# A change to a kernel

A Trainium2 kernel in raw Bass. Each change is traced through the code before it is run; then its result is given, and at the end why.

## The inputs

From the reference program:

~~~python
D_MODEL = 1024
BATCH = 1
SEQ = 256
DEPTH = 2
HEAD_DIM = 64
ROT_DIM = HEAD_DIM // 4
ROPE_THETA = 500000.0
Q_BLOCK = 128
NEG = -1e30
EPS = 1e-6
NSA_HEADS = 8
NSA_GROUPS = 2
NSA_REP = NSA_HEADS // NSA_GROUPS
CMP_LEN = 32
CMP_STRIDE = 16
CMP_HIDDEN = 256
SEL_LEN = 64
SEL_BLOCKS = 16
WINDOW = 512
DSA_HEADS = 8
IDX_HEADS = 8
IDX_DIM = 64
DSA_TOPK = 256
PEER_HEADS = 8
PEER_QDIM = 256
N_KEYS = 128
N_EXPERTS = N_KEYS * N_KEYS
PEER_HALF_TOPK = 16
PEER_TOPK = 16
PEER_TOKEN_BLOCK = 128
PLE_DIM = 256
MIX_A = NSA_HEADS * HEAD_DIM
MIX_B = DSA_HEADS * HEAD_DIM
IN_SIZES = (
    MIX_A,
    6 * NSA_GROUPS * HEAD_DIM,
    3 * NSA_HEADS,
    MIX_B,
    2 * HEAD_DIM,
    IDX_HEADS * IDX_DIM,
    IDX_DIM,
    IDX_HEADS,
    2 * D_MODEL,
)
IN_COLS = sum(IN_SIZES)
kernel_name = 'hybrid_nsa_dsa_peer_ple'
_drawn_inputs = setup_inputs
def setup_inputs(seed: int = 0) -> dict:
    key = jax.random.key(seed)
    ks = jax.random.split(key, 24)
    f32 = jnp.float32
    L = DEPTH
    def nrm(k, shape, scale):
        return jax.random.normal(k, shape, f32) * scale
    def gain(k, shape):
        return 1.0 + 0.05 * jax.random.normal(k, shape, f32)
    offset = jax.random.randint(ks[2], (BATCH, 1), 0, 1024, dtype=jnp.int32)
    positions = offset + jnp.arange(SEQ, dtype=jnp.int32)[None, :]
    return {
        'x': nrm(ks[0], (BATCH, SEQ, D_MODEL), 1.0),
        'p': nrm(ks[1], (DEPTH, BATCH, SEQ, PLE_DIM), 1.0),
        'positions': positions,
        'attn_norm': gain(ks[3], (L, D_MODEL)),
        'w_in': nrm(ks[4], (L, D_MODEL, IN_COLS), D_MODEL ** -0.5),
        'nsa_qk_gain': gain(ks[5], (L, 4, HEAD_DIM)),
        'cmp_pos': nrm(ks[6], (L, 2, CMP_LEN, HEAD_DIM), 0.1),
        'cmp_w1': nrm(ks[7], (L, 2, CMP_LEN * HEAD_DIM, CMP_HIDDEN), (CMP_LEN * HEAD_DIM) ** -0.5),
        'cmp_w2': nrm(ks[8], (L, 2, CMP_HIDDEN, HEAD_DIM), CMP_HIDDEN ** -0.5),
        'dsa_qk_gain': gain(ks[9], (L, 2, HEAD_DIM)),
        'w_branch_a': nrm(ks[10], (L, MIX_A, D_MODEL), MIX_A ** -0.5),
        'w_branch_b': nrm(ks[11], (L, MIX_B, D_MODEL), MIX_B ** -0.5),
        'w_out': nrm(ks[12], (L, D_MODEL, D_MODEL), 0.5 * D_MODEL ** -0.5),
        'ffn_norm': gain(ks[13], (L, D_MODEL)),
        'peer_wq': nrm(ks[14], (L, D_MODEL, PEER_HEADS * PEER_QDIM), D_MODEL ** -0.5),
        'peer_sub_keys': nrm(ks[15], (L, 2, N_KEYS, PEER_QDIM // 2), (PEER_QDIM // 2) ** -0.5),
        'peer_u': nrm(ks[16], (L, N_EXPERTS, D_MODEL), D_MODEL ** -0.5),
        'peer_v': nrm(ks[17], (L, N_EXPERTS, D_MODEL), PEER_HEADS ** -0.5),
        'ple_w': nrm(ks[18], (L, PLE_DIM, D_MODEL), PLE_DIM ** -0.5),
        'ple_gate_w': nrm(ks[19], (L, D_MODEL, D_MODEL), D_MODEL ** -0.5),
        'ple_norm': gain(ks[20], (L, D_MODEL)),
    }
def setup_inputs(seed=0):
    import zlib
    import numpy as np
    out = dict(_drawn_inputs(seed))
    spreads = {}
    factors = {'nsa_qk_gain': 3.166, 'dsa_qk_gain': 2.887}
    for name, (base, spread) in spreads.items():
        noise = np.random.default_rng([zlib.crc32(name.encode()), seed]).standard_normal(out[name].shape)
        drawn = base * np.exp(spread * noise) if base else spread * noise
        out[name] = jnp.asarray(drawn.astype(out[name].dtype))
    for name, factor in factors.items():
        out[name] = (out[name] * factor).astype(out[name].dtype)
    return out
~~~

## The kernel

This version passes the check below. Parts that the changes do not touch are left out, as marked.

~~~python
from contextlib import ExitStack
import concourse.bass as bass
from concourse import mybir
F32 = mybir.dt.float32
F32R = mybir.dt.float32r
BF16 = mybir.dt.bfloat16
I32 = mybir.dt.int32
U32 = mybir.dt.uint32
ALU = mybir.AluOpType
ACT = mybir.ActivationFunctionType
AX = mybir.AxisListType
P = 128
DEPTH, SEQ, D = 2, 256, 1024
NT = SEQ // P
NK = D // P
HD = 64
HEADS = 8
ROT2 = HD // 8
EPS = 1e-6
NEG = -1e30
GONE = -3e38
SCALE = HD ** -0.5
CMP_STRIDE, CMP_LEN, NCMP = 16, 32, 15
CP = 16
TOPK_ROUNDS = 64 // 8
PICKS = 16
NKEYS = 128
PLE = 256
C_NQ, C_KS, C_KW, C_DQ, C_KB, C_IQ, C_IK = 0, 512, 640, 768, 1280, 1344, 1856
C_VS, C_VW, C_CK, C_CV, C_VB, C_NG, C_IW = 1920, 2048, 2176, 2304, 2432, 2496, 2520
ROW = 2528
ROPE_SLOTS, NORM_SLOTS = 30, 21
ROW_BLOCKS = [(b * 512, min(512, ROW - b * 512)) for b in range((ROW + 511) // 512)]
BLK = 1024
B_ROW = 0
B_GATE = B_ROW + 4 * len(ROW_BLOCKS)
B_W1 = B_GATE + 16
B_BR = B_W1 + 8
B_OUT = B_BR + 8
B_WQ = B_OUT + 8
B_EXP = B_WQ + 16
NCHUNK = 128
B_PLEW = B_EXP + 2 * NCHUNK
B_PLEG = B_PLEW + 2
RING = 2
PAIRS = -(-(B_PLEG + 8) // 2)
PAIRS += -PAIRS % RING
ACT_HOTS = (1, 1)
BODY = 2
Q_GA, Q_GF, Q_GAIN, Q_CGAIN = 0, 8, 16, 16 + NORM_SLOTS * HD
Q_POS = Q_CGAIN + HD
Q_W2 = Q_POS + 32
Q_SUB = Q_W2 + 4 * HD
Q_END = Q_SUB + 2 * NKEYS
Q_PT = Q_END
Q_PLEN = Q_PT + 2 * SEQ
NPARAM = Q_PLEN + D
T_NQ, T_DQ, T_IQ, T_KS, T_KW, T_KB, T_IK = 0, 4, 8, 12, 14, 16, 17
T_SRC = [c + 128 * j for c in (C_NQ, C_DQ, C_IQ) for j in range(4)]
ITEMS = [(b, t, hf) for b in range(3) for t in range(NT) for hf in range(2)]
def build(nc, x_in, stream, params, positions, inv_freq, out):
    ctx = ExitStack()
    with ctx:
        def sb(name, shape, dt=F32):
            return ctx.enter_context(nc.sbuf_tensor(name, shape, dt))
        layer_sems = []
        def sem(name, cleared=True):
            s = ctx.enter_context(nc.semaphore(name))
            if cleared:
                layer_sems.append(s)
            return s
        ps = ctx.enter_context(nc.psum_tensor("ps", [P, 8, 512], F32))
        x = sb("x", [P, NT, D])
        hT = sb("hT", [P, NK, SEQ])
        hs = sb("hs", [P, 2, NK * SEQ], F32R)
        split = sb("split", [P, 2, 2, 2, BLK], F32R)
        wgt = sb("wgt", [P, 2, 2, SEQ], F32R)
        ring = sb("ring", [P, RING, 2, BLK])
        pT = sb("pT", [P, 2 * SEQ])
        ident = sb("ident", [P, P])
        iota = sb("iota", [P, P])
        causal = sb("causal", [P, SEQ])
        cmask = sb("cmask", [P, NT, CP])
# ... lines 84 to 97 left out
        G = big[:, :].rearrange("p (t i) -> p t i", t=SEQ)
        used = [0]
        def carve(n, *dims, **kw):
            a = big[:, used[0]:used[0] + n]
            used[0] += n
            assert used[0] <= SEQ * NKEYS
            return a.rearrange(*dims, **kw) if dims else a
# ... lines 105 to 110 left out
        Z = carve(2 * 16 * 2 * CP, "p (v j g n) -> p v j g n", v=2, j=16, g=2)
# ... lines 112 to 114 left out
        vcblk = carve(HEADS * HD, "p (h d) -> p h d", h=HEADS)
        kc = carve(HD)
        kcT = carve(2 * CP)
        relu = carve(HEADS * SEQ, "p (h s) -> p h s", h=HEADS)
        score = carve(NT * SEQ, "p (t s) -> p t s", t=NT)
        dmask = carve(NT * SEQ, "p (t s) -> p t s", t=NT)
        over = used[0]
        cdup = carve(NT * 4 * P, "p (t s c) -> p t s c", t=NT, s=4)
# ... lines 123 to 127 left out
        pc = carve(NT * P, "p (t c) -> p t c", t=NT)
# ... lines 129 to 145 left out
        which = carve(2 * NT * 128, "p (v t h k) -> p v t h k", v=2, t=NT, h=HEADS)
        whichf = carve(2 * NT * 128, "p (v t h k) -> p v t h k", v=2, t=NT, h=HEADS)
        picks = carve(3 * NT * 128, "p (v t h k) -> p v t h k", v=3, t=NT, h=HEADS)
        expo = carve(NT * 128, "p (t h k) -> p t h k", t=NT, h=HEADS)
# ... lines 150 to 163 left out
        sg = small[:, 92:140].rearrange("p (t s) -> p t s", t=NT)
# ... lines 165 to 170 left out
        csum = small[:, 352:368].rearrange("p (t h) -> p t h", t=NT)
        ccoef = small[:, 368:384].rearrange("p (t h) -> p t h", t=NT)
# ... lines 173 to 178 left out
        def bank(b, lo=0, hi=512):
            return ps[:, b, lo:hi]
# ... lines 181 to 186 left out
        pair_free = sem("pair_free", False)
# ... lines 188 to 198 left out
        row_ps = sem("row_ps")
        row_ready = sem("row_ready")
        mg_ps = sem("mg_ps")
        mg_ready = sem("mg_ready")
        cdup_ready = sem("cdup_ready")
        sg_ready = sem("sg_ready")
# ... lines 205 to 207 left out
        cmp_ps = sem("cmp_ps")
# ... lines 209 to 213 left out
        relu_ready = sem("relu_ready")
# ... lines 215 to 217 left out
        cs_exp = sem("cs_exp")
        pc_ready = sem("pc_ready")
        pcT_ps = sem("pcT_ps")
        pcT_ready = sem("pcT_ready")
        oc_ps = sem("oc_ps")
# ... lines 223 to 228 left out
        y_added = sem("y_added")
# ... lines 230 to 239 left out
        gexp_in = sem("gexp_in")
        gexp_out = sem("gexp_out")
# ... lines 242 to 246 left out
        g_ready = sem("g_ready")
        hs_ready = sem("hs_ready")
        hi_ready = sem("hi_ready")
        lo_ready = sem("lo_ready")
        plen_in = sem("plen_in")
        act_ps = sem("act_ps")
        act_ready = sem("act_ready")
# ... lines 254 to 259 left out
        ENGINES = 4
        block = ctx.enter_context(nc.Block())
        @block.sync
        def _(sp):
# ... lines 264 to 266 left out
            for s in range(RING):
                sp.dma_start(ring[:, s, :, :], stream[s]).then_inc(pair_full[s], 16)
            with sp.Fori(1, DEPTH * PAIRS // RING) as turn:
                for s in range(RING):
                    need = sp.snap(turn * RING + (s + 1 - RING))
                    src = sp.snap(turn * RING + s)
                    sp.wait_ge(pair_free, need)
                    sp.dma_start(ring[:, s, :, :],
                                 stream[bass.ds(src, 1)].rearrange("o p b c -> p (o b) c")).then_inc(pair_full[s], 16)
# ... lines 276 to 279 left out
        def _(g):
# ... lines 281 to 302 left out
            with g.Fori(0, DEPTH) as layer:
                for n, v in enumerate(rms_steps):
                    g.wait_ge(rms_in, n + 1)
                    flat = v if len(v.shape) == 2 else v.rearrange("p a b -> p (a b)")
                    g.tensor_tensor(flat, flat, minus_half[0:v.shape[0], 0:flat.shape[1]], ALU.pow).then_inc(rms_out, 1)
                g.drain().then_inc(layer_done, 1)
                g.wait_ge(layer_done, layer * ENGINES + ENGINES)
                g.sem_inc(layer_over, 1)
                for s in layer_sems:
# ... lines 312 to 314 left out
        def _(a):
# ... lines 316 to 320 left out
            def norm_squares():
                for t in range(NT):
                    a.activation(junk, x[:, t, :], ACT.Square, accum_out=ss[:, t:t + 1])
                    a.drain()
                a.drain().then_inc(squares, 1)
            def norm_hT(m, b0, gain):
                for j in range(4):
                    a.wait_ge(xT_ps, 4 * m + j + 1)
                    for k in (2 * j, 2 * j + 1):
                        src = bank(b0 + j, (k % 2) * SEQ, (k % 2 + 1) * SEQ)
                        ins = a.activation(hT[:, k, :], src, ACT.Copy,
                                           scale=1.0 if gain is None else par[:, gain + k:gain + k + 1])
                    ins.then_inc(hT_ready, 1)
            with a.Fori(0, DEPTH) as layer:
# ... lines 335 to 355 left out
                a.activation(hidT[:, :, :], bank(2, 0, 64).rearrange("p (f c) -> p f c", f=2),
                             ACT.Gelu_apprx_tanh).then_inc(hid_ready, 1)
                a.wait_ge(cmp_ps, 3)
                for half in range(2):
                    ins = a.activation(hidv[:, half, :].rearrange("p (g r n) -> p g r n", g=2, r=4),
# ... lines 361 to 363 left out
                for n in range(9):
                    a.wait_ge(qk_ps, n + 1)
                    a.activation(qkT[:, 2 * n:2 * n + 2, :], bank(4 + n % 4).rearrange("p (s t) -> p s t", s=2),
                                 ACT.Copy).then_inc(qk_ready, 1)
                for t in range(NT):
                    keys = (t + 1) * P
# ... lines 370 to 373 left out
                    for j in range(HEADS // per):
                        ins = a.activation(relu[:, j * per:(j + 1) * per, 0:keys],
                                           bank(2 * t + j).rearrange("p (h s) -> p h s", h=per), ACT.Relu, scale=SCALE)
                    ins.then_inc(relu_ready, 1)
                for t in range(NT):
                    a.wait_ge(cs_sub, t + 1)
                    a.activation(pc[:, t, :], pc[:, t, :], ACT.Exp, scale=SCALE).then_inc(cs_exp, 1)
                a.wait_ge(pcT_ps, 1)
                a.activation(relu[:, 0:1, :], bank(6, 0, 256).rearrange("p (h s) -> p h s", h=1),
                             ACT.Copy).then_inc(pcT_ready, 1)
                def exps(i):
                    _, t, _ = ITEMS[i]
                    a.wait_ge(sm_ready, i + 1)
                    if i >= 2:
                        a.wait_ge(pT_ps, i - 1)
                    for h in range(4):
                        ins = a.activation(prob[:, i % 2, h, 0:(t + 1) * P], sm[:, i % 2, h, 0:(t + 1) * P], ACT.Exp,
                                           scale=SCALE, bias=nmax[:, i, h:h + 1], accum_out=sums[:, i, h:h + 1])
                    a.drain().then_inc(prob_ready, 1)
                def copies(i):
                    _, t, _ = ITEMS[i]
                    a.wait_ge(pT_ps, i + 1)
                    if i >= 2:
                        a.wait_ge(o_ps, i - 1)
                    for b in range(t + 1):
                        ins = a.activation(probT[:, i % 2, b, :], bank(4 + b), ACT.Copy)
                    ins.then_inc(pT_ready, 1)
                for i in range(len(ITEMS)):
                    exps(i)
                    if i:
                        copies(i - 1)
                copies(len(ITEMS) - 1)
                for n in range(4):
                    a.wait_ge(yT_ps, n + 1)
                    a.activation(yT[:, n // 2, 2 * (n % 2):2 * (n % 2) + 2, :],
                                 bank(n).rearrange("p (k t) -> p k t", k=2), ACT.Copy).then_inc(yT_ready, 1)
                a.wait_ge(xn_ready, 2)
                norm_squares()
                norm_hT(1, 4, Q_GF)
                a.drain()
                a.activation(hs[:, 0, :], hT[:, :, :].rearrange("p k t -> p (k t)"), ACT.Copy).then_inc(hs_ready, 1)
                for n in range(8):
                    a.wait_ge(q_ps, n + 1)
                    a.activation(qPT[:, 2 * n:2 * n + 2, :], bank(n % 2).rearrange("p (c t) -> p c t", c=2),
                                 ACT.Copy).then_inc(q_ready, 1)
                    if n % 2:
                        for t in range(NT):
                            a.wait_ge(ks_ps, (n // 2) * 2 + t + 1)
                            a.activation(keyscore[:, t, 2 * n - 2:2 * n + 2, :],
                                         bank(2 + t).rearrange("p (c n) -> p c n", c=4), ACT.Copy).then_inc(ks_ready, 1)
                first_pair = B_EXP // 2
                turns = PAIRS // RING * 16
                def round_block(slot, blk):
                    a.activation(split[:, slot, blk, 0, :], ring[:, slot, blk, :], ACT.Copy).then_inc(hi_ready, 1)
                def gelu(j, acts, weights):
                    a.wait_ge(act_ps, acts)
                    a.wait_ge(wgt_ready, weights)
                    a.activation(act[:, j % 2, :], bank(4 + j % 2, 0, SEQ), ACT.Gelu_apprx_tanh).then_inc(act_ready, 1)
                for p, blks in ((first_pair, (0, 1)), (first_pair + 1, (0,))):
                    a.wait_ge(pair_full[p % RING], layer * turns + 16 * (p // RING + 1))
                    if p > first_pair:
                        a.wait_ge(gexp_in, 1)
                        a.activation(expo[:, :, :, :], expo[:, :, :, :], ACT.Exp).then_inc(gexp_out, 1)
                    for blk in blks:
                        round_block(p % RING, blk)
                a.wait_ge(pickT_ps, 1)
                a.activation(pickT[:, 0:2, :], bank(6).rearrange("p (v t) -> p v t", v=2), ACT.Copy).then_inc(pickT_ready, 1)
                a.activation(neg2[:, :], bank(6, SEQ, 2 * SEQ), ACT.Copy, scale=-1.0)
                a.activation(pickT[:, 2, :], bank(7, 0, SEQ), ACT.Copy).then_inc(pickT_ready, 1)
                a.drain()
                a.sem_inc(g_ready, 2)
                def hots(b, step, token):
                    a.wait_ge(g_ps, step + 1)
                    for j in range(4 - ACT_HOTS[b], 4):
                        a.activation(onehot2[:, b, j, :], iota[:, :], ACT.Abs, bias=neg2[:, token(j)])
                    a.drain()
                    for j in range(4 - ACT_HOTS[b], 4):
                        ins = a.activation(onehot2[:, b, j, :], onehot2[:, b, j, :], ACT.Relu, scale=-2.0,
                                           bias=pickT[:, 2, token(j)])
                    ins.then_inc(act_hot_ready, 1)
                def table(b, step, at):
                    a.wait_ge(g_ps, step + 3)
                    a.activation(big[:, at], bank(6 + b), ACT.Copy).then_inc(g_ready, 1)
                hots(0, 0, lambda j: slice(j, j + 1))
                with a.Fori(0, SEQ // 8 - 1) as i:
# ... lines 459 to 497 left out
        def _(v):
# ... lines 499 to 528 left out
            def rsqrt_mean(step, src, n):
                v.tensor_scalar(rms_steps[step], src, 1.0 / n, EPS, ALU.mult, ALU.add).then_inc(rms_in, 1)
                v.wait_ge(rms_out, step + 1)
            def norm_x(m):
                v.wait_ge(squares, m + 1)
                rsqrt_mean((0, 3, 5)[m], ss[:, :], D)
                for t in range(NT):
                    ins = v.tensor_scalar(xn[:, t, :], x[:, t, :], rstd[:, t:t + 1], None, ALU.mult)
                ins.then_inc(xn_ready, 1)
# ... lines 538 to 555 left out
            with v.Fori(0, DEPTH) as layer:
# ... lines 557 to 623 left out
                v.drain().then_inc(kc_ready, 1)
                v.wait_ge(cmp_ps, 5)
                v.tensor_copy(kcT, bank(3, 128, 128 + 2 * CP)).then_inc(kcT_ready, 1)
                for t in range(NT):
                    keys = (t + 1) * P
                    sc = score[:, t, 0:keys]
                    cm = causal[:, SEQ - keys:SEQ]
                    v.wait_ge(relu_ready, t + 1)
                    for h in range(HEADS):
                        v.scalar_tensor_tensor(sc, relu[:, h % 2 * 4 + h // 2, 0:keys], iwb[:, t, h:h + 1], cm if h == 0 else sc,
                                               ALU.mult, ALU.add)
                        v.drain()
                    v.drain().then_inc(relu_used, 1)
                for r in range(TOPK_ROUNDS):
                    for t in range(NT):
                        v.max(top8[:, t, :], score[:, t, 0:(t + 1) * P])
                    v.drain()
                    for t in range(NT):
                        v.match_replace(score[:, t, 0:(t + 1) * P], top8[:, t, :], score[:, t, 0:(t + 1) * P], GONE)
                    v.drain()
                for t in range(NT):
                    keys = (t + 1) * P
                    v.tensor_scalar(dmask[:, t, 0:keys], score[:, t, 0:keys], 0.5 * GONE, NEG, ALU.is_gt, ALU.mult)
                v.drain()
                for t in range(NT):
                    keys = (t + 1) * P
                    v.tensor_tensor(dmask[:, t, 0:keys], dmask[:, t, 0:keys], causal[:, SEQ - keys:SEQ], ALU.add)
                v.drain()
                v.wait_ge(cs_ps, 1)
                for t in range(NT):
                    pcv = pc[:, t, :].rearrange("p (h n) -> p h n", h=HEADS)
# ... lines 655 to 660 left out
                    v.drain()
                    v.tensor_tensor(pcv, pcv, cmax[:, t, :].unsqueeze(2).broadcast_to([P, HEADS, CP]), ALU.subtract)
                    v.drain().then_inc(cs_sub, 1)
                for t in range(NT):
                    pcv = pc[:, t, :].rearrange("p (h n) -> p h n", h=HEADS)
                    v.wait_ge(cs_exp, t + 1)
                    v.tensor_reduce(csum[:, t, :], pcv, AX.X, ALU.add)
                    v.drain()
                    v.reciprocal(ccoef[:, t, :], csum[:, t, :])
                    v.tensor_tensor(pcv, pcv, cmask[:, t, :].unsqueeze(1).broadcast_to([P, HEADS, CP]), ALU.mult)
                    v.drain()
                v.wait_ge(sg_ready, 1)
                v.tensor_tensor(ccoef[:, :, :], ccoef[:, :, :], sg[:, :, 0:8], ALU.mult)
                v.drain().then_inc(pc_ready, 1)
                for t in range(NT):
                    v.wait_ge(oc_ps, t + 1)
                    v.tensor_tensor(y[:, 0, t, :].rearrange("p (h d) -> p h d", h=HEADS),
                                    bank(t).rearrange("p (h d) -> p h d", h=HEADS),
                                    ccoef[:, t, :].unsqueeze(2).broadcast_to([P, HEADS, HD]), ALU.mult)
                v.drain().then_inc(y_added, 1)
                def masked(i):
                    b, t, _ = ITEMS[i]
                    keys = (t + 1) * P
                    mk = dmask[:, t, 0:keys] if b == 2 else causal[:, SEQ - keys:SEQ]
                    v.wait_ge(s_ps, i + 1)
                    if i >= 2:
                        v.wait_ge(prob_ready, i - 1)
                    for h in range(4):
                        src = bank(2 * (i % 2) + h % 2, (h // 2) * keys, (h // 2 + 1) * keys)
                        v.tensor_tensor_reduce(out=sm[:, i % 2, h, 0:keys], in0=src, in1=mk, scale=1.0, scalar=GONE,
                                               op0=ALU.add, op1=ALU.max, accum_out=maxes[:, i, h:h + 1])
                    v.drain()
                    v.tensor_scalar(nmax[:, i, :], maxes[:, i, :], -SCALE, None, ALU.mult)
                    v.drain().then_inc(sm_ready, 1)
                def weighted(i):
                    b, t, hf = ITEMS[i]
                    v.wait_ge(prob_ready, i + 1)
                    v.reciprocal(coef[:, i, :], sums[:, i, :])
                    v.drain()
                    if b < 2:
                        v.tensor_tensor(coef[:, i, :], coef[:, i, :],
                                        sg[:, t, 8 * (b + 1) + 4 * hf:8 * (b + 1) + 4 * hf + 4], ALU.mult)
                        v.drain()
                    v.wait_ge(o_ps, i + 1)
                    cf = coef[:, i, :].unsqueeze(2).broadcast_to([P, 4, HD])
                    src = bank(6 + i % 2, 0, 256).rearrange("p (h d) -> p h d", h=4)
                    if b == 2:
                        v.tensor_tensor(y[:, 1, t, 256 * hf:256 * hf + 256].rearrange("p (h d) -> p h d", h=4),
                                        src, cf, ALU.mult)
                    else:
                        v.tensor_tensor(o_tmp[:, 0:256].rearrange("p (h d) -> p h d", h=4), src, cf, ALU.mult)
                        v.drain()
                        v.tensor_tensor(y[:, 0, t, 256 * hf:256 * hf + 256], y[:, 0, t, 256 * hf:256 * hf + 256],
                                        o_tmp[:, 0:256], ALU.add)
                    v.drain().then_inc(y_added, 1)
                for i in range(len(ITEMS)):
                    masked(i)
                    if i >= 2:
                        weighted(i - 2)
                weighted(len(ITEMS) - 2)
                weighted(len(ITEMS) - 1)
                v.wait_ge(mg_ready, 8)
                for m in range(NK):
# ... lines 724 to 737 left out
                v.tensor_tensor(hs[:, 1, :], hT[:, :, :].rearrange("p k t -> p (k t)"), hs[:, 0, :].bitcast(F32),
                                ALU.subtract).then_inc(hs_ready, 1)
                shape = [P, 2, PICKS, PICKS]
                first_pair = B_EXP // 2
                def rest_of(slot, block):
                    return v.tensor_tensor(split[:, slot, block, 1, :], ring[:, slot, block, :],
                                           split[:, slot, block, 0, :].bitcast(F32), ALU.subtract)
                for g in range(HEADS // 2):
                    if g == HEADS // 2 - 1:
                        v.wait_ge(hi_ready, 2)
                        rest_of(first_pair % RING, 0)
                        rest_of(first_pair % RING, 1).then_inc(pair_free, 1)
                    v.wait_ge(ks_ready, NT * (g + 1))
                    both = [(t, c) for t in range(NT) for c in range(4 * g, 4 * g + 4)]
                    heads = [(t, h) for t in range(NT) for h in range(2 * g, 2 * g + 2)]
# ... lines 753 to 808 left out
                    for t in range(NT):
                        for s in range(2):
                            eq = (cand if s == 0 else candrest)[:, t, hs_, :].rearrange("p h (k j) -> p h k j", k=PICKS)
                            v.tensor_reduce(picks[:, s, t, hs_, :], eq, AX.X, ALU.add)
                v.wait_ge(gexp_out, 1)
                v.tensor_reduce(gsum[:, :, :], expo[:, :, :, :], AX.X, ALU.add)
                v.drain()
                v.reciprocal(grec[:, :, :], gsum[:, :, :])
                v.drain()
                v.tensor_tensor(picks[:, 2], expo[:, :, :, :],
                                grec[:, :, :].unsqueeze(3).broadcast_to([P, NT, HEADS, PICKS]), ALU.mult)
                v.drain().then_inc(picks_ready, 1)
                v.wait_ge(hi_ready, 3)
                rest_of((first_pair + 1) % RING, 0).then_inc(lo_ready, 1)
                v.sem_inc(wgt_ready, 2)
                v.wait_ge(pickT_ready, 2)
                with v.Fori(0, SEQ // 8) as i:
                    for b in range(2):
                        v.wait_ge(g_ps, i * 2 + (b + 1))
# ... lines 828 to 836 left out
                def weights(j, chunk, acts, used):
                    v.wait_ge(act_ready, acts)
                    v.tensor_tensor(act[:, j % 2, :], act[:, j % 2, :], G[:, :, chunk].squeeze(2), ALU.mult)
                    v.drain()
                    v.wait_ge(wgt_used, used)
                    v.tensor_copy(wgt[:, j % 2, 0, :], act[:, j % 2, :])
                    v.drain()
                    v.tensor_tensor(wgt[:, j % 2, 1, :], act[:, j % 2, :], wgt[:, j % 2, 0, :].bitcast(F32),
                                    ALU.subtract).then_inc(wgt_ready, 1)
                with v.Fori(0, NCHUNK // BODY - 1) as i:
                    for j in range(BODY):
# ... lines 848 to 878 left out
        def _(pe):
            pe.wait_ge(consts_pool, 1)
            pe.wait_ge(consts_dve, 1)
            with pe.Fori(0, DEPTH) as layer:
                turns = PAIRS // RING * 16
                def block_of(n):
                    return ring[:, (n // 2) % RING, n % 2, :]
                def arrive(n):
                    if n % 2 == 0:
                        p = n // 2
                        pe.wait_ge(pair_full[p % RING], layer * turns + 16 * (p // RING + 1))
                owed = [0]
                def settle(ins):
                    if owed[0]:
                        ins.then_inc(pair_free, owed[0])
                        owed[0] = 0
                def norm_T(m, b0):
                    pe.wait_ge(xn_ready, [1, 3, 5][m])
                    for j in range(4):
                        for k in (2 * j, 2 * j + 1):
                            for t in range(NT):
                                ins = pe.transpose(bank(b0 + j, (k % 2) * SEQ + t * P, (k % 2) * SEQ + t * P + P),
                                                   xn[:, t, k * P:(k + 1) * P], ident[:, :])
                                settle(ins)
                        ins.then_inc(xT_ps, 1)
                    pe.wait_ge(hT_ready, 4 * (m + 1))
                norm_T(0, 4)
                for cb, (c0, w) in enumerate(ROW_BLOCKS):
                    for t in range(NT):
                        n = cb * NT + t
                        if n >= 4:
                            pe.wait_ge(row_ready, n - 3)
                        for k in range(NK):
                            blk = B_ROW + 4 * cb + k // 2
                            if t == 0 and k % 2 == 0:
                                arrive(blk)
                            wv = block_of(blk).rearrange("p (k c) -> p k c", k=2)
                            ins = pe.matmul(bank(n % 4, 0, w), hT[:, k, t * P:(t + 1) * P], wv[:, k % 2, 0:w],
                                            start=(k == 0), stop=(k == NK - 1))
                            settle(ins)
                            if t == NT - 1 and k == 3:
                                ins.then_inc(pair_free, 1)
                        owed[0] += t == NT - 1
                        ins.then_inc(row_ps, 1)
                for c in range(16):
                    blk = B_GATE + c
                    arrive(blk)
                    if c % 2 == 0 and c >= 4:
                        pe.wait_ge(mg_ready, c // 2 - 1)
                    wv = block_of(blk).rearrange("p (k c) -> p k c", k=NK)
# ... lines 929 to 932 left out
                    if c % 2:
                        ins.then_inc(mg_ps, 1)
                        owed[0] += 1
                pe.wait_ge(cdup_ready, 1)
                for kv in range(2):
                    for gr in range(2):
                        for t in range(NT):
                            ins = pe.transpose(bank(kv, gr * SEQ + t * P, gr * SEQ + t * P + P),
                                               cdup[:, t, 2 * kv + gr, :], ident[:, :])
                            settle(ins)
                ins.then_inc(cmp_ps, 1)
                pe.wait_ge(rope_done, 1)
                def transposes(n):
                    if n >= 4:
                        pe.wait_ge(qk_ready, n - 3)
                    for s in (2 * n, 2 * n + 1):
                        for t in range(NT):
                            src = rows[:, t, T_SRC[s]:T_SRC[s] + P] if s < T_KS else kdup[:, t, s - T_KS, :]
                            ins = pe.transpose(bank(4 + n % 4, (s % 2) * SEQ + t * P, (s % 2) * SEQ + t * P + P),
                                               src, ident[:, :])
                            settle(ins)
                    ins.then_inc(qk_ps, 1)
# ... lines 955 to 984 left out
                def side(h):
                    return (h % 2) * HD
# ... lines 987 to 1003 left out
                                        qkT[lo:lo + HD, T_NQ + h // 2, t * P:(t + 1) * P],
                                        kcT[lo:lo + HD, gr * CP:(gr + 1) * CP], start=True, stop=True)
                ins.then_inc(cs_ps, 1)
                pe.wait_ge(pc_ready, 1)
                for t in range(NT):
                    ins = pe.transpose(bank(6, t * P, t * P + P), pc[:, t, :], ident[:, :])
                ins.then_inc(pcT_ps, 1)
                pe.wait_ge(pcT_ready, 1)
                pe.wait_ge(relu_ready, 2)
                for t in range(NT):
                    pe.matmul(bank(t), relu[:, 0, t * P:(t + 1) * P], vcblk[:, :, :].rearrange("p h d -> p (h d)"),
                              start=True, stop=True).then_inc(oc_ps, 1)
                pe.wait_ge(y_added, 1)
                def scores(i):
                    b, t, hf = ITEMS[i]
                    keys = (t + 1) * P
                    if i >= 2:
                        pe.wait_ge(sm_ready, i - 1)
                    for j in range(4):
                        h = 4 * hf + j
                        lo = side(h)
                        q = (T_DQ if b == 2 else T_NQ) + h // 2
                        k = (T_KS + h // 4, T_KW + h // 4, T_KB)[b]
                        ins = pe.matmul(bank(2 * (i % 2) + j % 2, (j // 2) * keys, (j // 2 + 1) * keys),
                                        qkT[lo:lo + HD, q, t * P:(t + 1) * P], qkT[lo:lo + HD, k, 0:keys],
                                        start=True, stop=True)
                    ins.then_inc(s_ps, 1)
                def prob_T(i):
                    _, t, _ = ITEMS[i]
                    pe.wait_ge(prob_ready, i + 1)
                    if i >= 1:
                        pe.wait_ge(pT_ready, i)
                    for b in range(t + 1):
                        for j in range(4):
                            ins = pe.transpose(bank(4 + b, j * P, (j + 1) * P), prob[:, i % 2, j, b * P:(b + 1) * P],
                                               ident[:, :])
                    ins.then_inc(pT_ps, 1)
                def outputs(i):
                    b, t, hf = ITEMS[i]
                    pe.wait_ge(pT_ready, i + 1)
                    if i >= 2:
                        pe.wait_ge(y_added, i)
                    for j in range(4):
                        col = (C_VS + (4 * hf + j) // 4 * HD, C_VW + (4 * hf + j) // 4 * HD, C_VB)[b]
                        for kb in range(t + 1):
                            ins = pe.matmul(bank(6 + i % 2, j * HD, (j + 1) * HD),
                                            probT[:, i % 2, kb, j * P:(j + 1) * P], rows[:, kb, col:col + HD],
                                            start=(kb == 0), stop=(kb == t))
                    ins.then_inc(o_ps, 1)
                n_items = len(ITEMS)
                scores(0)
                for i in range(n_items):
                    if i + 1 < n_items:
                        scores(i + 1)
                    prob_T(i)
                    if i:
                        outputs(i - 1)
                outputs(n_items - 1)
                pe.wait_ge(y_added, n_items + 1)
                for n in range(4):
                    m = n // 2
# ... lines 1065 to 1132 left out
                PASSES = ((0, 0), (0, 1), (1, 0))
                def pre_act(b, slot, block):
                    for k in range(NK):
                        for n, (s_, m) in enumerate(PASSES):
                            ins = pe.matmul(bank(4 + b, 0, SEQ), split[:, slot, block, s_, k * P:(k + 1) * P],
                                            hs[:, m, k * SEQ:(k + 1) * SEQ], start=(k == 0 and n == 0),
                                            stop=(k == NK - 1 and n == 2))
                    return ins
# ... lines 1141 to 1162 left out
                def product(b, slot, block, last=False):
                    for n in range(4):
                        t = n // 2
                        for s_, m in PASSES:
                            ins = pe.matmul(bank(n), wgt[:, b, s_, t * P:(t + 1) * P],
                                            split[:, slot, block, m, (n % 2) * 512:(n % 2) * 512 + 512],
                                            start=False, stop=last and s_ == 1, skip_group_check=True)
                    return ins
                def chunk(i, j):
                    slot = (first_pair + 1 + j) % RING
                    pe.wait_ge(lo_ready, i * BODY + (j + 1))
                    pe.wait_ge(wgt_ready, i * BODY + (j + 3))
                    product(j % 2, slot, 0).then_inc(wgt_used, 1)
                    pe.wait_ge(pair_free, layer * PAIRS + (i * BODY + (first_pair + j + 2)))
                    return slot
# ... lines 1178 to 1206 left out
        for cb, (c0, w) in enumerate(ROW_BLOCKS):
            v = b[B_ROW + 4 * cb:B_ROW + 4 * cb + 4].reshape(4, P, 2, 512)
            v[:, :, :, :w] = rows[:, :, :, c0:c0 + w].transpose(0, 2, 1, 3)
        def columns(w):
            return w.reshape(NK, P, -1, P).transpose(2, 1, 0, 3).reshape(-1, P, BLK)
# ... lines 1212 to 1244 left out
def kernel(**inputs):
# ... lines 1246 to 1252 left out
    for gr in range(2):
# ... lines 1254 to 1263 left out
    args = [nc.dram_tensor(n, a.shape, mybir.dt.from_np(a.dtype), kind="ExternalInput").ap() for n, a in arrays.items()]
    o = nc.dram_tensor("out_0", (1, SEQ, D), F32, kind="ExternalOutput").ap()
# ... lines 1266 to 1269 left out
~~~

## The check

Each version is built for the chip and then run in the instruction-level simulator with its race detector on. The run must end, and the outputs must be finite and agree with the reference within bounds. A version can fail by a data race, a semaphore race, a deadlock, NaN or inf, wrong values, a read of memory that it has not written, or a refusal by the build. The simulator fills memory that was never written with NaN and refuses most reads of bytes that still belong to an earlier tile.

## Change 1, to the kernel above

~~~diff
--- before.py
+++ after.py
@@ -305,6 +305,17 @@
                     g.wait_ge(rms_in, n + 1)
                     flat = v if len(v.shape) == 2 else v.rearrange("p a b -> p (a b)")
                     g.tensor_tensor(flat, flat, minus_half[0:v.shape[0], 0:flat.shape[1]], ALU.pow).then_inc(rms_out, 1)
+                    if n == 3:
+                        first_pair = B_EXP // 2
+                        g.wait_ge(hi_ready, 2)
+                        for p, blk, done in ((0, 0, None), (0, 1, pair_free), (1, 0, lo_ready)):
+                            slot = (first_pair + p) % RING
+                            if p:
+                                g.wait_ge(hi_ready, 3)
+                            ins = g.tensor_tensor(split[:, slot, blk, 1, :], ring[:, slot, blk, :],
+                                                  split[:, slot, blk, 0, :].bitcast(F32), ALU.subtract)
+                            if done:
+                                ins.then_inc(done, 1)
                 g.drain().then_inc(layer_done, 1)
                 g.wait_ge(layer_done, layer * ENGINES + ENGINES)
                 g.sem_inc(layer_over, 1)
@@ -378,9 +389,6 @@
                 for t in range(NT):
                     a.wait_ge(cs_sub, t + 1)
                     a.activation(pc[:, t, :], pc[:, t, :], ACT.Exp, scale=SCALE).then_inc(cs_exp, 1)
-                a.wait_ge(pcT_ps, 1)
-                a.activation(relu[:, 0:1, :], bank(6, 0, 256).rearrange("p (h s) -> p h s", h=1),
-                             ACT.Copy).then_inc(pcT_ready, 1)
                 def exps(i):
                     _, t, _ = ITEMS[i]
                     a.wait_ge(sm_ready, i + 1)
@@ -400,6 +408,10 @@
                     ins.then_inc(pT_ready, 1)
                 for i in range(len(ITEMS)):
                     exps(i)
+                    if i == 0:
+                        a.wait_ge(pcT_ps, 1)
+                        a.activation(relu[:, 0:1, :], bank(6, 0, 256).rearrange("p (h s) -> p h s", h=1),
+                                     ACT.Copy).then_inc(pcT_ready, 1)
                     if i:
                         copies(i - 1)
                 copies(len(ITEMS) - 1)
@@ -431,11 +443,10 @@
                     a.activation(act[:, j % 2, :], bank(4 + j % 2, 0, SEQ), ACT.Gelu_apprx_tanh).then_inc(act_ready, 1)
                 for p, blks in ((first_pair, (0, 1)), (first_pair + 1, (0,))):
                     a.wait_ge(pair_full[p % RING], layer * turns + 16 * (p // RING + 1))
-                    if p > first_pair:
-                        a.wait_ge(gexp_in, 1)
-                        a.activation(expo[:, :, :, :], expo[:, :, :, :], ACT.Exp).then_inc(gexp_out, 1)
                     for blk in blks:
                         round_block(p % RING, blk)
+                a.wait_ge(gexp_in, 1)
+                a.activation(expo[:, :, :, :], expo[:, :, :, :], ACT.Exp).then_inc(gexp_out, 1)
                 a.wait_ge(pickT_ps, 1)
                 a.activation(pickT[:, 0:2, :], bank(6).rearrange("p (v t) -> p v t", v=2), ACT.Copy).then_inc(pickT_ready, 1)
                 a.activation(neg2[:, :], bank(6, SEQ, 2 * SEQ), ACT.Copy, scale=-1.0)
@@ -634,21 +645,22 @@
                                                ALU.mult, ALU.add)
                         v.drain()
                     v.drain().then_inc(relu_used, 1)
-                for r in range(TOPK_ROUNDS):
+                def topk_round():
                     for t in range(NT):
                         v.max(top8[:, t, :], score[:, t, 0:(t + 1) * P])
                     v.drain()
                     for t in range(NT):
                         v.match_replace(score[:, t, 0:(t + 1) * P], top8[:, t, :], score[:, t, 0:(t + 1) * P], GONE)
                     v.drain()
-                for t in range(NT):
-                    keys = (t + 1) * P
-                    v.tensor_scalar(dmask[:, t, 0:keys], score[:, t, 0:keys], 0.5 * GONE, NEG, ALU.is_gt, ALU.mult)
-                v.drain()
-                for t in range(NT):
-                    keys = (t + 1) * P
-                    v.tensor_tensor(dmask[:, t, 0:keys], dmask[:, t, 0:keys], causal[:, SEQ - keys:SEQ], ALU.add)
-                v.drain()
+                def dsa_mask():
+                    for t in range(NT):
+                        keys = (t + 1) * P
+                        v.tensor_scalar(dmask[:, t, 0:keys], score[:, t, 0:keys], 0.5 * GONE, NEG, ALU.is_gt, ALU.mult)
+                    v.drain()
+                    for t in range(NT):
+                        keys = (t + 1) * P
+                        v.tensor_tensor(dmask[:, t, 0:keys], dmask[:, t, 0:keys], causal[:, SEQ - keys:SEQ], ALU.add)
+                    v.drain()
                 v.wait_ge(cs_ps, 1)
                 for t in range(NT):
                     pcv = pc[:, t, :].rearrange("p (h n) -> p h n", h=HEADS)
@@ -661,23 +673,6 @@
                     v.drain()
                     v.tensor_tensor(pcv, pcv, cmax[:, t, :].unsqueeze(2).broadcast_to([P, HEADS, CP]), ALU.subtract)
                     v.drain().then_inc(cs_sub, 1)
-                for t in range(NT):
-                    pcv = pc[:, t, :].rearrange("p (h n) -> p h n", h=HEADS)
-                    v.wait_ge(cs_exp, t + 1)
-                    v.tensor_reduce(csum[:, t, :], pcv, AX.X, ALU.add)
-                    v.drain()
-                    v.reciprocal(ccoef[:, t, :], csum[:, t, :])
-                    v.tensor_tensor(pcv, pcv, cmask[:, t, :].unsqueeze(1).broadcast_to([P, HEADS, CP]), ALU.mult)
-                    v.drain()
-                v.wait_ge(sg_ready, 1)
-                v.tensor_tensor(ccoef[:, :, :], ccoef[:, :, :], sg[:, :, 0:8], ALU.mult)
-                v.drain().then_inc(pc_ready, 1)
-                for t in range(NT):
-                    v.wait_ge(oc_ps, t + 1)
-                    v.tensor_tensor(y[:, 0, t, :].rearrange("p (h d) -> p h d", h=HEADS),
-                                    bank(t).rearrange("p (h d) -> p h d", h=HEADS),
-                                    ccoef[:, t, :].unsqueeze(2).broadcast_to([P, HEADS, HD]), ALU.mult)
-                v.drain().then_inc(y_added, 1)
                 def masked(i):
                     b, t, _ = ITEMS[i]
                     keys = (t + 1) * P
@@ -713,10 +708,37 @@
                         v.tensor_tensor(y[:, 0, t, 256 * hf:256 * hf + 256], y[:, 0, t, 256 * hf:256 * hf + 256],
                                         o_tmp[:, 0:256], ALU.add)
                     v.drain().then_inc(y_added, 1)
+                def compressed_probs():
+                    for t in range(NT):
+                        pcv = pc[:, t, :].rearrange("p (h n) -> p h n", h=HEADS)
+                        v.wait_ge(cs_exp, t + 1)
+                        v.tensor_reduce(csum[:, t, :], pcv, AX.X, ALU.add)
+                        v.drain()
+                        v.reciprocal(ccoef[:, t, :], csum[:, t, :])
+                        v.tensor_tensor(pcv, pcv, cmask[:, t, :].unsqueeze(1).broadcast_to([P, HEADS, CP]), ALU.mult)
+                        v.drain()
+                    v.wait_ge(sg_ready, 1)
+                    v.tensor_tensor(ccoef[:, :, :], ccoef[:, :, :], sg[:, :, 0:8], ALU.mult)
+                    v.drain().then_inc(pc_ready, 1)
+                def compressed_out():
+                    for t in range(NT):
+                        v.wait_ge(oc_ps, t + 1)
+                        v.tensor_tensor(y[:, 0, t, :].rearrange("p (h d) -> p h d", h=HEADS),
+                                        bank(4 + t).rearrange("p (h d) -> p h d", h=HEADS),
+                                        ccoef[:, t, :].unsqueeze(2).broadcast_to([P, HEADS, HD]), ALU.mult)
+                    v.drain().then_inc(y_added, 1)
                 for i in range(len(ITEMS)):
+                    if i == TOPK_ROUNDS:
+                        dsa_mask()
                     masked(i)
+                    if i == 0:
+                        compressed_probs()
+                    if i == 1:
+                        compressed_out()
                     if i >= 2:
                         weighted(i - 2)
+                    if i < TOPK_ROUNDS:
+                        topk_round()
                 weighted(len(ITEMS) - 2)
                 weighted(len(ITEMS) - 1)
                 v.wait_ge(mg_ready, 8)
@@ -743,10 +765,6 @@
                     return v.tensor_tensor(split[:, slot, block, 1, :], ring[:, slot, block, :],
                                            split[:, slot, block, 0, :].bitcast(F32), ALU.subtract)
                 for g in range(HEADS // 2):
-                    if g == HEADS // 2 - 1:
-                        v.wait_ge(hi_ready, 2)
-                        rest_of(first_pair % RING, 0)
-                        rest_of(first_pair % RING, 1).then_inc(pair_free, 1)
                     v.wait_ge(ks_ready, NT * (g + 1))
                     both = [(t, c) for t in range(NT) for c in range(4 * g, 4 * g + 4)]
                     heads = [(t, h) for t in range(NT) for h in range(2 * g, 2 * g + 2)]
@@ -818,8 +836,6 @@
                 v.tensor_tensor(picks[:, 2], expo[:, :, :, :],
                                 grec[:, :, :].unsqueeze(3).broadcast_to([P, NT, HEADS, PICKS]), ALU.mult)
                 v.drain().then_inc(picks_ready, 1)
-                v.wait_ge(hi_ready, 3)
-                rest_of((first_pair + 1) % RING, 0).then_inc(lo_ready, 1)
                 v.sem_inc(wgt_ready, 2)
                 v.wait_ge(pickT_ready, 2)
                 with v.Fori(0, SEQ // 8) as i:
@@ -904,24 +920,33 @@
                     pe.wait_ge(hT_ready, 4 * (m + 1))
                 norm_T(0, 4)
                 for cb, (c0, w) in enumerate(ROW_BLOCKS):
-                    for t in range(NT):
-                        n = cb * NT + t
-                        if n >= 4:
-                            pe.wait_ge(row_ready, n - 3)
-                        for k in range(NK):
-                            blk = B_ROW + 4 * cb + k // 2
-                            if t == 0 and k % 2 == 0:
-                                arrive(blk)
-                            wv = block_of(blk).rearrange("p (k c) -> p k c", k=2)
-                            ins = pe.matmul(bank(n % 4, 0, w), hT[:, k, t * P:(t + 1) * P], wv[:, k % 2, 0:w],
-                                            start=(k == 0), stop=(k == NK - 1))
-                            settle(ins)
-                            if t == NT - 1 and k == 3:
-                                ins.then_inc(pair_free, 1)
-                        owed[0] += t == NT - 1
-                        ins.then_inc(row_ps, 1)
+                    for half in range(2):
+                        arrive(B_ROW + 4 * cb + 2 * half)
+                        for t in range(NT):
+                            n = cb * NT + t
+                            if n >= 4 and half == 0:
+                                pe.wait_ge(row_ready, n - 3)
+                            for k in range(4 * half, 4 * half + 4):
+                                wv = block_of(B_ROW + 4 * cb + k // 2).rearrange("p (k c) -> p k c", k=2)
+                                ins = pe.matmul(bank(n % 4, 0, w), hT[:, k, t * P:(t + 1) * P], wv[:, k % 2, 0:w],
+                                                start=(k == 0), stop=(k == NK - 1))
+                                settle(ins)
+                            if half == 1:
+                                ins.then_inc(row_ps, 1)
+                        owed[0] += 1
+                def raw_T():
+                    pe.wait_ge(cdup_ready, 1)
+                    for kv in range(2):
+                        for gr in range(2):
+                            for t in range(NT):
+                                ins = pe.transpose(bank(kv, gr * SEQ + t * P, gr * SEQ + t * P + P),
+                                                   cdup[:, t, 2 * kv + gr, :], ident[:, :])
+                                settle(ins)
+                    ins.then_inc(cmp_ps, 1)
                 for c in range(16):
                     blk = B_GATE + c
+                    if c == 2:
+                        raw_T()
                     arrive(blk)
                     if c % 2 == 0 and c >= 4:
                         pe.wait_ge(mg_ready, c // 2 - 1)
@@ -933,14 +958,6 @@
                     if c % 2:
                         ins.then_inc(mg_ps, 1)
                         owed[0] += 1
-                pe.wait_ge(cdup_ready, 1)
-                for kv in range(2):
-                    for gr in range(2):
-                        for t in range(NT):
-                            ins = pe.transpose(bank(kv, gr * SEQ + t * P, gr * SEQ + t * P + P),
-                                               cdup[:, t, 2 * kv + gr, :], ident[:, :])
-                            settle(ins)
-                ins.then_inc(cmp_ps, 1)
                 pe.wait_ge(rope_done, 1)
                 def transposes(n):
                     if n >= 4:
@@ -1004,16 +1021,6 @@
                                         qkT[lo:lo + HD, T_NQ + h // 2, t * P:(t + 1) * P],
                                         kcT[lo:lo + HD, gr * CP:(gr + 1) * CP], start=True, stop=True)
                 ins.then_inc(cs_ps, 1)
-                pe.wait_ge(pc_ready, 1)
-                for t in range(NT):
-                    ins = pe.transpose(bank(6, t * P, t * P + P), pc[:, t, :], ident[:, :])
-                ins.then_inc(pcT_ps, 1)
-                pe.wait_ge(pcT_ready, 1)
-                pe.wait_ge(relu_ready, 2)
-                for t in range(NT):
-                    pe.matmul(bank(t), relu[:, 0, t * P:(t + 1) * P], vcblk[:, :, :].rearrange("p h d -> p (h d)"),
-                              start=True, stop=True).then_inc(oc_ps, 1)
-                pe.wait_ge(y_added, 1)
                 def scores(i):
                     b, t, hf = ITEMS[i]
                     keys = (t + 1) * P
@@ -1031,6 +1038,8 @@
                 def prob_T(i):
                     _, t, _ = ITEMS[i]
                     pe.wait_ge(prob_ready, i + 1)
+                    if i == 0:
+                        pe.wait_ge(y_added, 1)
                     if i >= 1:
                         pe.wait_ge(pT_ready, i)
                     for b in range(t + 1):
@@ -1051,7 +1060,16 @@
                                             start=(kb == 0), stop=(kb == t))
                     ins.then_inc(o_ps, 1)
                 n_items = len(ITEMS)
+                pe.wait_ge(relu_ready, 2)
                 scores(0)
+                pe.wait_ge(pc_ready, 1)
+                for t in range(NT):
+                    ins = pe.transpose(bank(6, t * P, t * P + P), pc[:, t, :], ident[:, :])
+                ins.then_inc(pcT_ps, 1)
+                pe.wait_ge(pcT_ready, 1)
+                for t in range(NT):
+                    pe.matmul(bank(4 + t), relu[:, 0, t * P:(t + 1) * P], vcblk[:, :, :].rearrange("p h d -> p (h d)"),
+                              start=True, stop=True).then_inc(oc_ps, 1)
                 for i in range(n_items):
                     if i + 1 < n_items:
                         scores(i + 1)
~~~

### Trace

1. Diff, hunk by hunk.
- Pool: after `rms_steps` n == 3, three subtracts write `split[..,1,:]` from `ring`; it waits `hi_ready` 2 then 3, and increments `pair_free` and `lo_ready`.
- ACT: the pcT copy (bank 6 to `relu`) moves behind `exps(0)`; the `expo` Exp moves behind all three `round_block` calls.
- DVE: top-k rounds, `dsa_mask`, `compressed_probs` and `compressed_out` are interleaved with the items; `compressed_out` reads banks 4 and 5 instead of 0 and 1. The three `rest_of` calls and two `hi_ready` waits leave DVE.
- PE rows: each half pair runs both t; the direct `pair_free` increment becomes `owed`.
- PE `raw_T` (banks 0, 1) moves from after the gates to c == 2.
- PE attention: `scores(0)` comes before the pc transpose; the products use banks 4+t; `y_added` 1 is awaited in `prob_T(0)`.

2. Row loop. For cb=0, half 0 does `arrive(0)`, t=0 in bank 0 over k=0..3, then t=1 in bank 1; half 1 does `arrive(2)` and k=4..7. Do two open accumulation groups clear each other? By the Trainium skill's PSUM page, `first_mm` clears only its own bank, and n%4 differs. For cb=2, n=4 and 5 wait `row_ready` 1 and 2 when cb*NT+t gives those values; in the last block cb=4, n=8 and 9 wait 5 and 6 before restarting banks 0 and 1. Correction: n=4 belongs to cb=2 with NT=2, and cb=4 is indeed n=8, 9. Both waits sit at half 0, before the start matmul.

3. Ring release. Half 0 leaves owed 1, settled on the first matmul of the next pair. MATMULs complete in order by the TensorE page, so both t reads have ended. `arrive` of pair p+1 precedes that settle only for a pair already allowed by pair p-1's release, which settled on pair p's first matmul. Total: ten pairs, ten increments, as before.

4. `raw_T` at c == 2. Banks 0 and 1 last held row outputs 8 and 9. Are those read out? `cdup` takes raw columns from 2176 on, which lie in row block 4 (2048..2527), so its producer must follow those copies; the producer itself is left out. Could the new `cdup_ready` wait deadlock? At c == 2 only `mg_ps` 1 has been issued. A producer that first consumed further gate results would stall. Those DVE and ACT lines, and the gate's bank numbers, are left out; no printed line shows such a producer. In the former code `raw_T` carried no visible `mg_ready` wait either, and this alone does not settle the gate banks.

5. Attention order on all engines. DVE: cs_sub, `masked(0)`, `compressed_probs`, round 0, `masked(1)`, `compressed_out`, round 1. PE: `scores(0)`, wait `pc_ready`, transpose, wait `pcT_ready`, products, `scores(1)`, `prob_T(0)`. ACT: both cs_exp, `exps(0)`, wait `pcT_ps`, pcT copy, `exps(1)`. Is there a cycle? `masked(0)` needs s_ps 1, already issued; `pc_ready` needs cs_exp, ahead of `exps(0)`; `exps(0)` needs sm_ready 1; `masked(1)` needs `scores(1)`, which needs only pcT. `prob_T(0)` then waits `y_added` 1, which follows `masked(1)` and oc_ps 2. Everything advances.

6. PSUM. Indexer outputs sit at `bank(2*t+j)`: t=0 banks 0, 1; t=1 banks 2 to 5. `pe.wait_ge(relu_ready, 2)` now precedes `scores(0)` and so covers banks 0..5. Products go to 4 and 5, read by DVE after oc_ps 1 and 2; `prob_T(0)` first rewrites bank 4 after `y_added` 1. `outputs(0)` takes bank 6 only after pT_ready 1, behind the ACT copy on ACT's in-order stream. The cs result bank is left out; were it 0 or 1, `scores(0)` would need cs read first. It had to avoid the live indexer banks 0..5 already, as no relu wait is printed ahead of it, though part of that code is left out.

7. SBUF order. The copy into `relu[:,0]` follows `pc_ready`, which DVE issues after all scoring reads of `relu`. `weighted(0)` at i=2 reads `y[:,0]` after `compressed_out` at i=1, with drains. `y_added` is 1 for compressed, then item i gives i+2; `outputs(2)` waits 2, meaning `weighted(0)`; total 13 matches n_items+1. Does `sm` share bytes with `pc`? `sm`'s carving is left out; `score`, `dmask` and `relu` are carved before `over`.

8. Top-k count. TOPK_ROUNDS is 8: rounds at i=0..7. ITEMS 8 is the first b == 2, and `dsa_mask()` runs just before `masked(8)`. Middle trip i=4 uses `causal`, not `dmask`. The count and first read agree. `top8` and `score` have drains around them.

9. Pool subtracts. Operands are all SBUF, so the rule that GpSimd cannot touch PSUM is kept. ACT saw `pair_full`, wrote the high part, then incremented `hi_ready`, so both inputs are ready. Does Pool stall a norm? Step 3 is the norm for m=1; Q work follows, and `hi_ready` 3 no longer waits for `gexp_in`. Step 4 is left out, but after `norm_hT(1, 4, Q_GF)` ACT's path to `hi_ready` 3 uses q_ps, ks_ps and the ring only. No printed cycle. Each Pool core reads only its own partitions, and the chain carries no Pool-to-Pool dependency. Pool's `pair_free` increment follows the second subtract; does it cover the first's read of block 0? Every core takes both instructions in turn, and the completion waits for all eight cores.

10. Mixed incrementers. First `pair_free` then `lo_ready` came from DVE; now Pool gives the first and DVE presumably the later ones in the left-out loop. Could PE's `lo_ready` 1 be met by DVE's increment? For i=0, j=0 PE waits `lo_ready` 1, `wgt_ready` 3, then `pair_free` first_pair+2; j=1 waits `lo_ready` 2. Whether DVE's second increment is held behind a PE consumption of the first depends on lines left out (848 to 878, 459 to 497). PE's earlier `pair_free` releases are ordered: ACT waits the last ks_ps before `hi_ready`, after the settle. This place stays open.

11. ACT's moved Exp. DVE signals `gexp_in` without now waiting on `hi_ready`; ACT reaches it after the rounds; DVE's `gsum` waits `gexp_out` 1. The removed DVE ordering of split low parts must be replaced at PE by `pair_free` or `lo_ready`; `chunk` uses both, and the first pre_act's wait is left out.

12. Forecast. No printed line shows a failure. The riskiest new access printed is `scores(0)` into banks 0 and 1 and the product into banks 4 and 5, closed by `pe.wait_ge(relu_ready, 2)` and the `y_added` wait in `prob_T(0)`. The remaining risk is a semaphore race on `lo_ready` or `pair_free` between Pool and DVE, then a stall at `cdup_ready`. A pass is the more likely result.

Verdict before the run: it passes the check (chance of passing: 60 in 100).

### Result

The version failed with a semaphore race.

~~~text
SemaphoreRace: DVE (I-1719) increments semaphore 170:lo_ready from 1 to 2 and is not ordered after PE (I-2947)'s wait for it >= 1, which can be met by Pool (I-126) (incremented it to 1) and also by this update: on hardware the wait may pass after either.
~~~

## Trying a fix

Step 10 found it: Pool (I-126) brings `lo_ready` (170) to 1, DVE (I-1719) brings it to 2, and PE (I-2947) waits for 1. Moving the subtracts removed the order between the increments. DVE must follow Pool's increment; a wait before its loop supplies that.

~~~diff
--- before.py
+++ after.py
@@ -837,4 +837,5 @@
                                 grec[:, :, :].unsqueeze(3).broadcast_to([P, NT, HEADS, PICKS]), ALU.mult)
                 v.drain().then_inc(picks_ready, 1)
+                v.wait_ge(lo_ready, 1)
                 v.sem_inc(wgt_ready, 2)
                 v.wait_ge(pickT_ready, 2)
~~~

Every later DVE increment of `lo_ready` now follows Pool's, which PE's wait counts. Pool's `pair_free` increment and ring reads come before it in Pool's order, so later DVE releases likely follow them too. Counts are unchanged, and Pool needs only `hi_ready` 3, which ACT gives before it waits for `gexp_in`, so no printed cycle arises. A fault later in the left-out expert loop or in layer two remains possible. Chance of passing: 80 in 100.

The patched version passed the check.

The run confirms that the wait before `v.sem_inc(wgt_ready, 2)` cures the race; the patched version was not run on a chip. It gives up DVE running past that line before Pool's third subtract ends. "DVE must follow Pool's increment" is too strong: following PE's wait would also do. "Pool needs only `hi_ready` 3" omits `rms_in` 4, for which Pool waits first. That DVE gives later `pair_free` releases is a guess at left-out lines.

## Why change 1 failed

For a wait for at least a count, an increment that it did not count is safe when ordered after the wait, or after the increments that the wait counted. Before the change DVE gave the first `lo_ready` count and the later one on its own stream, so the second condition held.

On a chip (not run) the message says the wait may pass after either. The Trainium skill's architecture page has engines ordered only by semaphores, so the product could read a low half of `split` that Pool has not finished. DVE's long work beforehand makes that unlikely.

The trace in hindsight. Step 10 asked the right question, "Could PE's `lo_ready` 1 be met by DVE's increment?", and then left it open. Step 12 ranked the race as a remaining risk below a pass.

Step 10 made the answer depend on whether DVE's second increment is held behind a PE consumption. The other half, an order from Pool to DVE, was not traced, and it would have been enough. The print speaks to it: Pool increments `lo_ready` once per layer, while `chunk` waits for `i * BODY + (j + 1)`, so later counts need another source. The removed line shows DVE incrementing this semaphore, and the change adds no DVE wait on Pool's signal.

Step 11 noted that the removed DVE ordering had to be replaced, but looked only at PE's waits. Those do not tell one incrementer's count from another's.

Step 12's other worry, a race on `pair_free` between Pool and DVE, was not reported, and the patched version still has Pool increment `pair_free`; its new wait also puts DVE's later work after that increment. The `cdup_ready` stall feared in step 4 did not occur in the patched version, which keeps `raw_T` at c == 2.

To carry over. When a change moves some of a semaphore's increments to another engine, check for each wait that every increment it does not count is ordered after the increments it counts, or after the wait itself. Otherwise an early count can pass for the missing one.
